# A change to a kernel

A Trainium2 kernel in Tile. Each change is traced through the code before it is run; then its result is given, and at the end why.

## The inputs

From the reference program:

~~~python
D_MODEL = 1024
BATCH = 1
SEQ = 1024
DEPTH = 1
D_CONV = D_MODEL
CONV_WIDTH = 3
HEAD_DIM = 64
HEADS_PER_GROUP = 8
DILATED_GROUPS = ((128, 1), (512, 4), (2048, 16))
N_ATTN_HEADS = HEADS_PER_GROUP * len(DILATED_GROUPS)
D_ATTN = N_ATTN_HEADS * HEAD_DIM
D_ATTN_OUT = HEADS_PER_GROUP * HEAD_DIM
BLOCK = 128
ROT_DIM = HEAD_DIM // 4
ROPE_THETA = 500000.0
PEER_HEADS = 8
PEER_N_KEYS = 128
PEER_N_EXPERTS = PEER_N_KEYS * PEER_N_KEYS
PEER_TOPK = 16
PEER_D_HALF = 128
PEER_D_QUERY = 2 * PEER_D_HALF
PEER_CHUNK = 128
RMS_EPS = 1e-6
kernel_name = "hybrid_gatedconv_dilatedattn_peer"
_drawn_inputs = setup_inputs
def setup_inputs(seed: int = 0) -> dict:
    key = jax.random.key(seed)
    ks = jax.random.split(key, 16)
    f32 = jnp.float32
    d_in = 3 * D_CONV + 3 * D_ATTN + 2 * D_MODEL
    x = jax.random.normal(ks[0], (BATCH, SEQ, D_MODEL), f32)
    offset = jax.random.randint(ks[1], (BATCH, 1), 0, 1024, dtype=jnp.int32)
    positions = (offset + jnp.arange(SEQ, dtype=jnp.int32)[None, :]).astype(jnp.int32)
    norm_mix = 1.0 + 0.01 * jax.random.normal(ks[2], (DEPTH, D_MODEL), f32)
    w_in = jax.random.normal(ks[3], (DEPTH, D_MODEL, d_in), f32) * D_MODEL ** -0.5
    conv_w = jax.random.normal(ks[4], (DEPTH, CONV_WIDTH, D_CONV), f32) * CONV_WIDTH ** -0.5
    w_conv_out = jax.random.normal(ks[5], (DEPTH, D_CONV, D_MODEL), f32) * D_CONV ** -0.5
    w_attn_out = jax.random.normal(ks[6], (DEPTH, D_ATTN_OUT, D_MODEL), f32) * D_ATTN_OUT ** -0.5
    gate_bias = 0.01 * jax.random.normal(ks[7], (DEPTH, 2, D_MODEL), f32)
    w_out = jax.random.normal(ks[8], (DEPTH, D_MODEL, D_MODEL), f32) * D_MODEL ** -0.5
    norm_ffn = 1.0 + 0.01 * jax.random.normal(ks[9], (DEPTH, D_MODEL), f32)
    peer_w_query = jax.random.normal(ks[10], (DEPTH, D_MODEL, PEER_HEADS * PEER_D_QUERY), f32) * D_MODEL ** -0.5
    peer_sub_keys = jax.random.normal(ks[11], (DEPTH, PEER_HEADS, 2, PEER_N_KEYS, PEER_D_HALF), f32) * PEER_D_HALF ** -0.5
    peer_down = jax.random.normal(ks[12], (DEPTH, PEER_N_EXPERTS, D_MODEL), f32) * D_MODEL ** -0.5
    peer_up = jax.random.normal(ks[13], (DEPTH, PEER_N_EXPERTS, D_MODEL), f32) * PEER_HEADS ** -0.5
    final_norm = 1.0 + 0.01 * jax.random.normal(ks[14], (D_MODEL,), f32)
    return {"x": x, "positions": positions, "norm_mix": norm_mix, "w_in": w_in,
            "conv_w": conv_w, "w_conv_out": w_conv_out, "w_attn_out": w_attn_out,
            "gate_bias": gate_bias, "w_out": w_out, "norm_ffn": norm_ffn,
            "peer_w_query": peer_w_query, "peer_sub_keys": peer_sub_keys,
            "peer_down": peer_down, "peer_up": peer_up, "final_norm": final_norm}
def setup_inputs(seed=0):
    import zlib
    import numpy as np
    out = dict(_drawn_inputs(seed))
    spreads = {}
    factors = {'norm_mix': 8.796,
     'gate_bias': 24.18,
     'norm_ffn': 200.0,
     'final_norm': 188.709,
     'w_attn_out': 4.257}
    for name, (base, spread) in spreads.items():
        noise = np.random.default_rng([zlib.crc32(name.encode()), seed]).standard_normal(out[name].shape)
        drawn = base * np.exp(spread * noise) if base else spread * noise
        out[name] = __import__('jax').numpy.asarray(drawn.astype(out[name].dtype))
    for name, factor in factors.items():
        out[name] = (out[name] * factor).astype(out[name].dtype)
    return out
~~~

## The kernel

This version passes the check below. Lines that stand in the diff are not repeated here, as marked.

~~~python
from contextlib import ExitStack
import concourse.bass as bass
import concourse.tile as tile
from concourse import mybir
from concourse.masks import make_identity
from concourse._compat import with_exitstack
F32 = mybir.dt.float32
F32R = mybir.dt.float32r
I32 = mybir.dt.int32
U32 = mybir.dt.uint32
AF = mybir.ActivationFunctionType
ALU = mybir.AluOpType
AX = mybir.AxisListType
PSUM = bass.MemoryType.PSUM
P = 128
T = 1024
TH = 512
D = 1024
KD = D // P
EPS = 1e-6
NEG = -1.0e30
LOW = -3.0e38
# ... lines 23 to 45 stand in the diff
        return m8.tile([P, 4, TH], F32R, tag="big", name=name)
    ident = const.tile([P, P], F32, name="ident")
    make_identity(nc, ident)
    ones = const.tile([P, P], F32, name="ones")
    V.memset(ones, 1.0)
    diff = const.tile([P, P], F32, name="diff")
    G.iota(diff, pattern=[[1, P]], base=0, channel_multiplier=-1, allow_small_or_imprecise_dtypes=True)
    band = const.tile([P, 2, P], F32, name="band")
    V.tensor_scalar(band[:, 0], diff, 0.0, NEG, op0=ALU.is_lt, op1=ALU.mult)
    V.tensor_scalar(band[:, 1], diff, 0.0, NEG, op0=ALU.is_gt, op1=ALU.mult)
    di = const.tile([P, P], I32, name="di")
    G.iota(di, pattern=[[1, P]], base=P, channel_multiplier=-1)
    V.tensor_scalar(di, di, 3, None, op0=ALU.bitwise_and)
    V.tensor_copy(diff, di)
    comb = const.tile([P, 2, P], F32, name="comb")
    V.tensor_scalar(comb[:, 0], diff, 0.0, NEG, op0=ALU.not_equal, op1=ALU.mult)
    V.tensor_tensor(comb[:, 1], comb[:, 0], band[:, 1], op=ALU.min)
    io16 = const.tile([P, 16], F32, name="io16")
    G.iota(io16, pattern=[[1, 16]], base=0, channel_multiplier=0, allow_small_or_imprecise_dtypes=True)
    sel = const.tile([8, 4, P], F32, name="sel")
    G.iota(sel, pattern=[[-2, 4], [-1, 2], [0, 64]], base=0, channel_multiplier=1,
           allow_small_or_imprecise_dtypes=True)
    V.tensor_scalar(sel, sel, 0.0, None, op0=ALU.is_equal)
    rc = const.tile([P, 2], F32, name="rc")
    nc.sync.dma_start(rc, rotc)
    nmix = const.tile([P, KD], F32, name="nmix")
    nc.sync.dma_start(nmix, norm_mix)
    cw = const.tile([P, KD, 3], F32, name="cw")
# ... lines 74 to 92 stand in the diff
        hi = wp.tile([P, n, D // n], F32R, tag="hi", name="hi")
        S.copy(hi, raw)
        lo = wp.tile([P, n, D // n], F32R, tag="lo", name="lo")
        G.tensor_tensor(lo, raw, hi.bitcast(F32), op=ALU.subtract)
        return hi, lo
    def mm3(ps, l, r, first, last):
        PE.matmul(ps, l[0], r[0], start=first, stop=False)
        PE.matmul(ps, l[0], r[1], start=False, stop=False)
        PE.matmul(ps, l[1], r[0], start=False, stop=last)
    def split(hi, lo, src, eng=None):
        S.copy(hi, src)
        (eng or V).tensor_tensor(lo, src, hi.bitcast(F32), op=ALU.subtract)
    def project(w, act, nk=KD):
        ps = pj.tile([P, TH], F32, tag="pj", name="ps")
        for k in range(nk):
            mm3(ps, (w[0][:, k], w[1][:, k]), (act[0][k // 4][:, k % 4], act[1][k // 4][:, k % 4]),
                k == 0, k == nk - 1)
        return ps
    def rstd_of(y, ss, t1):
        V.tensor_scalar(ss, ss, 1.0 / D, EPS, op0=ALU.mult, op1=ALU.add)
        S.sqrt(t1, ss)
        V.reciprocal(y, t1)
        V.tensor_tensor(t1, y, y, op=ALU.mult)
# ... lines 116 to 121 stand in the diff
        return t.rearrange("p (r i) -> p i r", r=4)
    def token_order(t, g):
        if g == 0:
            return t
        return t.rearrange("p (i r) -> p i r", r=4)
    def mixer(half):
        t0 = half * TH
        xh = [big("xh0"), big("xh1")]
        for a in range(2):
            nc.sync.dma_start(xh[a], xT[:, 4 * a:4 * a + 4, t0:t0 + TH])
        pss = pj.tile([P, TH], F32, tag="pj", name="pss")
        for k in range(KD):
            sq = w2k.tile([P, TH], F32, tag="t0", name="sq")
            S.activation(sq, xh[k // 4][:, k % 4], AF.Square)
            PE.matmul(pss, ones, sq, start=(k == 0), stop=(k == KD - 1))
        rs = w2k.tile([P, TH], F32, tag="Sn", bufs=1, name="rs")
        t1 = w2k.tile([P, TH], F32, tag="t1", name="t1")
        ss = w2k.tile([P, TH], F32, tag="t2", bufs=1, name="ss")
        V.tensor_copy(ss, pss)
        rstd_of(rs, ss, t1)
        uhi, ulo = [bigr("uhi0"), bigr("uhi1")], [bigr("ulo0"), bigr("ulo1")]
        for k in range(KD):
            u = w2k.tile([P, TH], F32, tag="t0", name="u")
            V.scalar_tensor_tensor(u, xh[k // 4][:, k % 4], nmix[:, k:k + 1], rs, op0=ALU.mult, op1=ALU.mult)
            split(uhi[k // 4][:, k % 4], ulo[k // 4][:, k % 4], u)
        U = (uhi, ulo)
        pi = w2k.tile([P, TH], I32, tag="t1", name="pi")
        nc.sync.dma_start(pi, pos[:, t0:t0 + TH].to_broadcast([P, TH]))
        ang = w2k.tile([P, TH], F32, tag="t2", bufs=1, name="ang")
        V.tensor_copy(ang, pi)
        V.tensor_scalar(ang, ang, rc[:, 0:1], None, op0=ALU.mult)
        nn = w2k.tile([P, TH], F32, tag="t1", name="nn")
        V.tensor_scalar(nn, ang, 0.15915494309189535, MAGIC, op0=ALU.mult, op1=ALU.add)
        V.tensor_scalar(nn, nn, MAGIC, None, op0=ALU.subtract)
        V.scalar_tensor_tensor(ang, nn, -TWO_PI_1, ang, op0=ALU.mult, op1=ALU.add)
        V.scalar_tensor_tensor(ang, nn, -TWO_PI_2, ang, op0=ALU.mult, op1=ALU.add)
        V.tensor_scalar(ang, ang, 3.1415925, -3.1415925, op0=ALU.min, op1=ALU.max)
        Sn = w2k.tile([P, TH], F32, tag="Sn", bufs=1, name="Sn")
        S.activation(Sn, ang, AF.Sin)
        V.tensor_scalar(Sn, Sn, rc[:, 1:2], None, op0=ALU.mult)
        ab = w2k.tile([P, TH], F32, tag="t1", name="ab")
        S.activation(ab, ang, AF.Abs)
        Cn = w2k.tile([P, TH], F32, tag="Cn", bufs=1, name="Cn")
        S.activation(Cn, ab, AF.Sin, bias=halfpi, scale=-1.0)
        swap = list(range(8, 16)) + list(range(8)) + list(range(16, 32))
        def rotate(dst, ps, g):
            raw = w2k.tile([P, TH], F32, tag="t0", name="rraw")
            S.copy(raw, ps)
            sw = w2k.tile([P, TH], F32, tag="t1", name="sw")
# ... lines 171 to 184 stand in the diff
                w = weights(w_v[g, k2], 2)
                for kk in range(2):
                    k = 2 * k2 + kk
                    for b in range(4):
                        def tok(u):
                            a = u[k // 4][:, k % 4]
                            if g == 0:
# ... lines 192 to 203 stand in the diff
            ll = sm.tile([P, 4, 8], F32, tag=f"ll{g}", bufs=1, name="ll")
# ... lines 205 to 210 stand in the diff
                    pr = slice(64 * e, 64 * e + 64)
                    vs = slice(64 * h, 64 * h + 64)
# ... lines 213 to 233 stand in the diff
                                               scalar=LOW, op0=ALU.add, op1=ALU.max, accum_out=mx[:, j:j + 1])
                    V.tensor_scalar(nm[:, b2:b2 + 2, h], mx, -0.125, None, op0=ALU.mult)
                    for j in range(2):
                        b = b2 + j
                        o = 0 if prev[j] else 1
                        S.activation(pm[:, j, o:], pm[:, j, o:], AF.Exp, bias=nm[:, b, h:h + 1], scale=0.125,
# ... lines 240 to 249 stand in the diff
                else:
                    S.copy(token_order(n_t[:, hp], g), natural(pvf, g))
            if half == 0:
                if g == 0:
                    G.tensor_copy(kprev, k_t[:, :, 3 * P:])
                    G.tensor_copy(vprev, v_t[:, 3])
                else:
                    nc.sync.dma_start(kv_d[g - 1, 0], k_t)
                    nc.sync.dma_start(kv_d[g - 1, 1], v_t)
        rws = []
        rbuf = [big("rbuf0"), big("rbuf1")]
        for g in range(3):
            pair = []
            for j in range(2):
                ps = psc.tile([P, TH], F32, tag="sc", name="pst")
                for b in range(4):
                    PE.transpose(ps[:8, b * P:b * P + P], stats[g][j][:, b], ident)
                rt = rbuf[j][:8, g]
                if g == 0:
                    V.tensor_copy(rt, ps[:8])
                else:
                    V.tensor_copy(token_order(rt, g), natural(ps[:8], g))
                pair.append(rt)
            rws.append(pair)
        low = rbuf[0][:8, 3]
        V.tensor_tensor(low, rws[0][0], rws[1][0], op=ALU.min)
        V.tensor_tensor(low, low, rws[2][0], op=ALU.min)
        den = rbuf[1][:8, 3]
        for g in range(3):
            a, l = rws[g]
            V.tensor_tensor(a, low, a, op=ALU.subtract)
            S.activation(a, a, AF.Exp)
            if g == 0:
                V.tensor_tensor(den, a, l, op=ALU.mult)
            else:
                V.tensor_tensor(l, a, l, op=ALU.mult)
                V.tensor_tensor(den, den, l, op=ALU.add)
        V.reciprocal(den, den)
        for g in range(3):
            V.tensor_tensor(rws[g][0], rws[g][0], den, op=ALU.mult)
        ohi, olo = bigr("ohi"), bigr("olo")
        for hp in range(4):
            acc = w2k.tile([P, TH], F32, tag="t0", name="oacc")
            for g in range(3):
                pb = psc.tile([P, TH], F32, tag="sc", name="pb")
                PE.matmul(pb, sel[:, hp], rws[g][0], start=True, stop=True)
                if g == 0:
                    V.tensor_tensor(acc, N[g][:, hp], pb, op=ALU.mult)
                else:
                    tt = w2k.tile([P, TH], F32, tag="t1", name="ott")
# ... lines 300 to 322 stand in the diff
        for c in range(KD):
            sg = []
            for j in range(2):
                pg = project(weights(w_proj[48 + 8 * j + c]), U)
                s1 = w2k.tile([P, TH], F32, tag="t0" if j == 0 else "t1", name="s1")
                S.activation(s1, pg, AF.Sigmoid, bias=gb[:, j, c:c + 1])
                sg.append(s1)
            py = project(weights(w_conv_out[c]), Y)
            dst = mg[c // 4][:, c % 4]
            V.tensor_tensor(dst, sg[0], py, op=ALU.mult)
            raw = wp.tile([P, 4, P], F32, tag="raw", name="rawa")
            nc.sync.dma_start(raw, w_attn_out[c])
            hi = wp.tile([P, 4, P], F32R, tag="hi", name="hia")
            lo = wp.tile([P, 4, P], F32R, tag="lo", name="loa")
            split(hi, lo, raw, G)
# ... lines 338 to 349 stand in the diff
            po = [pj.tile([P, TH], F32, tag="pj", name=f"po{tt}") for tt in range(4)]
            for k2 in range(4):
                w = weights(w_out[n, k2], 2)
                for kk in range(2):
                    k = 2 * k2 + kk
                    for tt in range(4):
# ... lines 356 to 373 stand in the diff
            for tt in range(4):
# ... lines 375 to 466 stand in the diff
                row = gt.tile([P, D], F32, tag="row", name="rowu")
# ... lines 468 to 483 stand in the diff
    from concourse.bass_utils import run_bass_kernel_spmd
    i = {n: np.asarray(a) for n, a in inputs.items()}
    x = i["x"][0]
    w_in = i["w_in"][0]
    proj = np.concatenate([w_in[:, :6144], w_in[:, 7680:]], axis=1)
    def chunks(w, k):
        return w.reshape(k, P, -1, P).transpose(2, 1, 0, 3)
    def moving(w):
        return w.reshape(4, 2, P, -1, TH).transpose(3, 0, 2, 1, 4)
    inv = np.array([1.0, 500000.0 ** -0.125, 500000.0 ** -0.25, 500000.0 ** -0.375, 500000.0 ** -0.5,
                    500000.0 ** -0.625, 500000.0 ** -0.75, 500000.0 ** -0.875], np.float32)
    rotc = np.zeros((P, 2), np.float32)
    for b in (0, 64):
        rotc[b:b + 8, 0] = inv
        rotc[b + 8:b + 16, 0] = inv
        rotc[b:b + 8, 1] = -1.0
        rotc[b + 8:b + 16, 1] = 1.0
    arrays = {
        "x": x,
        "xT": x.reshape(T, KD, P).transpose(2, 1, 0),
        "pos": i["positions"],
        "rotc": rotc,
        "norm_mix": i["norm_mix"].reshape(KD, P).T,
        "w_proj": chunks(proj, KD),
        "w_v": moving(w_in[:, 6144:7680]),
        "conv_w": i["conv_w"][0].reshape(3, KD, P).transpose(2, 1, 0),
        "w_conv_out": chunks(i["w_conv_out"][0], KD),
        "w_attn_out": chunks(i["w_attn_out"][0], 4),
        "gate_bias": i["gate_bias"][0].reshape(2, KD, P).transpose(2, 0, 1),
        "w_out": moving(i["w_out"][0]),
        "norm_ffn": i["norm_ffn"].reshape(1, D),
# ... lines 515 to 520 stand in the diff
    arrays = {f"in_{n}": np.ascontiguousarray(a) for n, a in arrays.items()}
    nc = bacc.Bacc("TRN2", target_bir_lowering=False, num_devices=1)
    args = [nc.dram_tensor(n, a.shape, mybir.dt.from_np(a.dtype), kind="ExternalInput").ap()
            for n, a in arrays.items()]
    out = nc.dram_tensor("out_0", (T, D), F32, kind="ExternalOutput").ap()
    with tile.TileContext(nc) as tc:
        hybrid_layer(tc, *args, out)
    r = run_bass_kernel_spmd(nc, [arrays], core_ids=[0])
    return r.results[0]["out_0"].reshape(1, T, D)
~~~

## The check

Each version is built for the chip and then run in the instruction-level simulator with its race detector on. The run must end, and the outputs must be finite and agree with the reference within bounds. A version can fail by a data race, a semaphore race, a deadlock, NaN or inf, wrong values, a read of memory that it has not written, or a refusal by the build. The simulator fills memory that was never written with NaN and refuses most reads of bytes that still belong to an earlier tile. Tile gives a tile its slot at its first write; tiles of one tag take their slots in the order in which the code first writes them, while other ready work may be reordered; a deadlock over slots is found when the kernel is built.

## Change 1, to the kernel above

~~~diff
--- before.py
+++ after.py
@@ -23,23 +23,29 @@
 TWO_PI_1 = 6.28125
 TWO_PI_2 = 1.935307179586476925286767e-3
 MAGIC = 12582912.0
+BIGS = 12
+ROWS = 4
+TC = 32
+NB = 4
+PACE = 1.95
 @with_exitstack
 def hybrid_layer(ctx, tc, x, xT, pos, rotc, norm_mix, w_proj, w_v, conv_w, w_conv_out, w_attn_out,
-                 gate_bias, w_out, norm_ffn, w_query, sub_keys, down, up, final_norm, out):
+                 gate_bias, w_out, norm_ffn, w_query, sub_keys, down, down_t, up, final_norm, out):
     nc = tc.nc
     V, S, G, PE = nc.vector, nc.scalar, nc.gpsimd, nc.tensor
     const = ctx.enter_context(tc.tile_pool(name="const", bufs=1))
-    m8 = ctx.enter_context(tc.tile_pool(name="m8", bufs=12))
+    m8 = ctx.enter_context(tc.tile_pool(name="m8", bufs=BIGS))
     wp = ctx.enter_context(tc.tile_pool(name="wp", bufs=2))
-    w2k = ctx.enter_context(tc.tile_pool(name="w2k", bufs=2))
-    sm = ctx.enter_context(tc.tile_pool(name="sm", bufs=2))
-    tk = ctx.enter_context(tc.tile_pool(name="tk", bufs=1))
-    gt = ctx.enter_context(tc.tile_pool(name="gt", bufs=4))
+    gt = ctx.enter_context(tc.tile_pool(name="gt", bufs=ROWS))
+    ex = ctx.enter_context(tc.tile_pool(name="ex", bufs=1))
     pj = ctx.enter_context(tc.tile_pool(name="pj", bufs=4, space=PSUM))
     psc = ctx.enter_context(tc.tile_pool(name="psc", bufs=2, space=PSUM))
     ppt = ctx.enter_context(tc.tile_pool(name="ppt", bufs=1, space=PSUM))
     ppv = ctx.enter_context(tc.tile_pool(name="ppv", bufs=1, space=PSUM))
     dram = ctx.enter_context(tc.tile_pool(name="dram", bufs=1, space=bass.MemoryType.DRAM))
+    mix = ExitStack()
+    w2k = mix.enter_context(tc.tile_pool(name="w2k", bufs=2))
+    sm = mix.enter_context(tc.tile_pool(name="sm", bufs=2))
     def big(name):
         return m8.tile([P, 4, TH], F32, tag="big", name=name)
     def bigr(name):
@@ -74,19 +80,22 @@
     nc.sync.dma_start(cw, conv_w)
     gb = const.tile([P, 2, KD], F32, name="gb")
     nc.sync.dma_start(gb, gate_bias)
-    nffn = const.tile([P, D], F32, name="nffn")
-    nc.sync.dma_start(nffn, norm_ffn.to_broadcast([P, D]))
-    nfin = const.tile([P, D], F32, name="nfin")
-    nc.sync.dma_start(nfin, final_norm.to_broadcast([P, D]))
     halfpi = const.tile([P, 1], F32, name="halfpi")
     V.memset(halfpi, 1.5707963267948966)
     carry = const.tile([P, KD, 2], F32, name="carry")
     V.memset(carry, 0.0)
-    kprev = const.tile([P, 4, P], F32, name="kprev")
-    vprev = const.tile([P, TH], F32, name="vprev")
+    iota = const.tile([P, P], F32, name="iota")
+    G.iota(iota, pattern=[[1, P]], base=0, channel_multiplier=0, allow_small_or_imprecise_dtypes=True)
+    kprev = sm.tile([P, 4, P], F32, bufs=1, name="kprev")
+    vprev = sm.tile([P, TH], F32, bufs=1, name="vprev")
     kv_d = dram.tile([2, 2, P, 4, TH], F32, name="kv_d")
     h1_d = dram.tile([T, D], F32, name="h1_d")
     u2_d = dram.tile([T, D], F32, name="u2_d")
+    g_d = dram.tile([TH // TC, P, P, TC], F32, name="g_d")
+    def row_scale(src):
+        g = wp.tile([P, D], F32, tag="raw", name="grow")
+        nc.sync.dma_start(g, src.to_broadcast([P, D]))
+        return g
     def weights(src, n=8):
         raw = wp.tile([P, n, D // n], F32, tag="raw", name="raw")
         nc.sync.dma_start(raw, src)
@@ -116,6 +125,9 @@
         V.tensor_tensor(t1, t1, ss, op=ALU.mult)
         V.tensor_scalar(t1, t1, -0.5, 1.5, op0=ALU.mult, op1=ALU.add)
         V.tensor_tensor(y, y, t1, op=ALU.mult)
+    def tokrow(tiles, tt):
+        return tiles[tt // 2].rearrange("p a b -> p (a b)")[:, (tt % 2) * D:(tt % 2) * D + D]
+    result = {}
     def natural(t, g):
         if g == 0:
             return t
@@ -171,14 +183,20 @@
             V.stream_shuffle(sw, raw, swap)
             G.tensor_tensor(sw, sw, Sn, op=ALU.mult)
             V.tensor_tensor(raw, raw, Cn, op=ALU.mult)
-            V.tensor_tensor(natural(dst, g), token_order(raw, g), token_order(sw, g), op=ALU.add)
+            for r, d in dst:
+                V.tensor_tensor(natural(d, g), token_order(raw[r], g), token_order(sw[r], g), op=ALU.add)
         N = []
         stats = []
         for g in range(3):
-            q_t, k_t = big("q_t"), big("k_t")
+            q_t, k_t = [big("q_t0"), big("q_t1")], big("k_t")
+            for e in range(2):
+                G.memset(q_t[e][64 - 64 * e:128 - 64 * e], 0.0)
             for hp in range(4):
-                rotate(q_t[:, hp], project(weights(w_proj[24 + 4 * g + hp]), U), g)
-                rotate(k_t[:, hp], project(weights(w_proj[36 + 4 * g + hp]), U), g)
+                rotate([(slice(64 * e, 64 * e + 64), q_t[e][64 * e:64 * e + 64, hp]) for e in range(2)],
+                       project(weights(w_proj[24 + 4 * g + hp]), U), g)
+                yield 6.0
+                rotate([(slice(0, P), k_t[:, hp])], project(weights(w_proj[36 + 4 * g + hp]), U), g)
+                yield 6.0
             v_t = big("v_t")
             pv4 = [pj.tile([P, TH], F32, tag="pj", name=f"pv{b}") for b in range(4)]
             for k2 in range(4):
@@ -192,12 +210,9 @@
                                 return a[:, b * P:b * P + P]
                             return a.rearrange("p (i r) -> p r i", r=4)[:, b]
                         mm3(pv4[b], (tok(uhi), tok(ulo)), (w[0][:, kk], w[1][:, kk]), k == 0, k == KD - 1)
+                yield 5.3
             for b in range(4):
                 S.copy(v_t[:, b], pv4[b])
-            if half == 1 and g > 0:
-                kp, vp = big("kp"), big("vp")
-                nc.sync.dma_start(kp, kv_d[g - 1, 0])
-                nc.sync.dma_start(vp, kv_d[g - 1, 1])
             n_t = big("n_t")
             N.append(n_t)
             nm = sm.tile([P, 4, 8], F32, tag=f"nm{g}", bufs=1, name="nm")
@@ -205,6 +220,11 @@
             stats.append((nm, ll))
             mask = comb if g == 2 else band
             for hp in range(4):
+                if half == 1 and g > 0:
+                    kp = sm.tile([P, TH], F32, tag="kp", name="kp")
+                    vp = sm.tile([P, 4, P], F32, tag="vp", name="vp")
+                    nc.sync.dma_start(kp, kv_d[g - 1, 0, :, hp])
+                    nc.sync.dma_start(vp, kv_d[g - 1, 1, :, :, hp * P:hp * P + P])
                 pv = ppv.tile([P, 4, P], F32, tag="pv", name="pv")
                 for b2, e in ((0, 0), (0, 1), (2, 0), (2, 1)):
                     h = 2 * hp + e
@@ -213,21 +233,21 @@
                     prev = []
                     for b in (b2, b2 + 1):
                         if g > 0:
-                            prev.append((kp[pr, hp, b * P:b * P + P], vp[:, b, vs]) if half else None)
+                            prev.append((kp[:, b * P:b * P + P], vp[:, b, 64 * e:64 * e + 64]) if half else None)
                         elif b > 0:
-                            prev.append((k_t[pr, hp, (b - 1) * P:b * P], v_t[:, b - 1, vs]))
+                            prev.append((k_t[:, hp, (b - 1) * P:b * P], v_t[:, b - 1, vs]))
                         else:
-                            prev.append((kprev[pr, hp], vprev[:, vs]) if half else None)
+                            prev.append((kprev[:, hp], vprev[:, vs]) if half else None)
                     sc = psc.tile([P, 2, 2, P], F32, tag="sc", name="sc")
-                    pm = sm.tile([P, 2, 2, P], F32, tag="pm", bufs=3, name="pm")
+                    pm = sm.tile([P, 2, 2, P], F32, tag="pm", bufs=2, name="pm")
                     mx = sm.tile([P, 2], F32, tag="mx", bufs=3, name="mx")
                     pt = ppt.tile([P, 2, 2, P], F32, tag="pt", name="pt")
                     pts = sm.tile([P, 2, 2, P], F32, tag="pts", name="pts")
                     for j in range(2):
                         bs = slice((b2 + j) * P, (b2 + j) * P + P)
                         if prev[j]:
-                            PE.matmul(sc[:, j, 0], q_t[pr, hp, bs], prev[j][0], start=True, stop=True)
-                        PE.matmul(sc[:, j, 1], q_t[pr, hp, bs], k_t[pr, hp, bs], start=True, stop=True)
+                            PE.matmul(sc[:, j, 0], q_t[e][:, hp, bs], prev[j][0], start=True, stop=True)
+                        PE.matmul(sc[:, j, 1], q_t[e][:, hp, bs], k_t[:, hp, bs], start=True, stop=True)
                     for j in range(2):
                         o = 0 if prev[j] else 1
                         V.tensor_tensor_reduce(out=pm[:, j, o:], in0=sc[:, j, o:], in1=mask[:, o:], scale=1.0,
@@ -240,10 +260,11 @@
                                      accum_out=ll[:, b, h:h + 1])
                         for c in range(o, 2):
                             PE.transpose(pt[:, j, c], pm[:, j, c], ident)
-                        V.tensor_copy(pts[:, j, o:], pt[:, j, o:])
+                        S.copy(pts[:, j, o:], pt[:, j, o:])
                         if prev[j]:
                             PE.matmul(pv[pr, b], prev[j][1], pts[:, j, 0], start=True, stop=False)
                         PE.matmul(pv[pr, b], v_t[:, b, vs], pts[:, j, 1], start=not prev[j], stop=True)
+                yield 6.0 * (1 + half) / 2
                 pvf = pv.rearrange("p b i -> p (b i)")
                 if g == 0:
                     S.copy(n_t[:, hp], pvf)
@@ -300,23 +321,25 @@
                     V.tensor_tensor(tt, N[g][:, hp], pb, op=ALU.mult)
                     V.tensor_tensor(acc, acc, tt, op=ALU.add)
             split(ohi[:, hp], olo[:, hp], acc)
+            yield 3.0
         yhi, ylo = [bigr("yhi0"), bigr("yhi1")], [bigr("ylo0"), bigr("ylo1")]
         for c in range(KD):
             pc = project(weights(w_proj[8 + c]), U)
             cg = w2k.tile([P, TH], F32, tag="t0", name="cg")
             S.copy(cg, pc)
             px = project(weights(w_proj[16 + c]), U)
-            z = w2k.tile([P, TH + 2], F32, tag="z", name="z")
+            z = w2k.tile([P, TH + 2], F32, tag="z", bufs=1, name="z")
             V.tensor_copy(z[:, 0:2], carry[:, c])
             V.tensor_tensor(z[:, 2:], cg, px, op=ALU.mult)
             V.tensor_copy(carry[:, c], z[:, TH:])
             cv = w2k.tile([P, TH], F32, tag="t1", name="cv")
-            V.tensor_scalar(cv, z[:, 0:TH], cw[:, c, 0:1], None, op0=ALU.mult)
+            S.activation(cv, z[:, 0:TH], AF.Copy, scale=cw[:, c, 0:1])
             V.scalar_tensor_tensor(cv, z[:, 1:TH + 1], cw[:, c, 1:2], cv, op0=ALU.mult, op1=ALU.add)
             V.scalar_tensor_tensor(cv, z[:, 2:TH + 2], cw[:, c, 2:3], cv, op0=ALU.mult, op1=ALU.add)
             pb = project(weights(w_proj[c]), U)
             V.tensor_tensor(cv, cv, pb, op=ALU.mult)
             split(yhi[c // 4][:, c % 4], ylo[c // 4][:, c % 4], cv)
+            yield 15.8
         Y = (yhi, ylo)
         O = ([ohi], [olo])
         mg = [big("mg0"), big("mg1")]
@@ -338,12 +361,11 @@
             pa = project((hi, lo), O, 4)
             V.tensor_tensor(sg[1], sg[1], pa, op=ALU.mult)
             V.tensor_tensor(dst, dst, sg[1], op=ALU.add)
+            yield 18.4
         mhi, mlo = [bigr("mhi0"), bigr("mhi1")], [bigr("mlo0"), bigr("mlo1")]
         for k in range(KD):
             split(mhi[k // 4][:, k % 4], mlo[k // 4][:, k % 4], mg[k // 4][:, k % 4])
         h1 = [big("h10"), big("h11")]
-        def tokrow(tiles, tt):
-            return tiles[tt // 2].rearrange("p a b -> p (a b)")[:, (tt % 2) * D:(tt % 2) * D + D]
         for tt in range(4):
             nc.sync.dma_start(tokrow(h1, tt), x[t0 + tt * P:t0 + tt * P + P])
         for n in range(2):
@@ -356,18 +378,21 @@
                         ts = slice(tt * P, tt * P + P)
                         mm3(po[tt], (mhi[k // 4][:, k % 4, ts], mlo[k // 4][:, k % 4, ts]),
                             (w[0][:, kk], w[1][:, kk]), k == 0, k == KD - 1)
+                yield 5.3
             for tt in range(4):
                 d = tokrow(h1, tt)[:, n * TH:n * TH + TH]
                 V.tensor_tensor(d, d, po[tt], op=ALU.add)
         u2 = [big("u20"), big("u21")]
+        nffn = row_scale(norm_ffn)
         for tt in range(4):
             hrow, urow = tokrow(h1, tt), tokrow(u2, tt)
             st = sm.tile([P, 3], F32, tag="st", name="st")
             S.activation(urow, hrow, AF.Square, accum_out=st[:, 0:1])
             rstd_of(st[:, 1:2], st[:, 0:1], st[:, 2:3])
             V.scalar_tensor_tensor(urow, hrow, st[:, 1:2], nffn, op0=ALU.mult, op1=ALU.mult)
-            nc.sync.dma_start(h1_d[t0 + tt * P:t0 + tt * P + P], hrow)
-            nc.sync.dma_start(u2_d[t0 + tt * P:t0 + tt * P + P], urow)
+            if half == 0:
+                nc.sync.dma_start(h1_d[t0 + tt * P:t0 + tt * P + P], hrow)
+                nc.sync.dma_start(u2_d[t0 + tt * P:t0 + tt * P + P], urow)
         vhi, vlo = [bigr("vhi0"), bigr("vhi1")], [bigr("vlo0"), bigr("vlo1")]
         for k in range(KD):
             ps = pj.tile([P, TH], F32, tag="pj", name="pst2")
@@ -375,92 +400,117 @@
                 PE.transpose(ps[:, tt * P:tt * P + P], tokrow(u2, tt)[:, k * P:k * P + P], ident)
             split(vhi[k // 4][:, k % 4], vlo[k // 4][:, k % 4], ps)
         U2 = (vhi, vlo)
-        top = m8.tile([P, 2, 4, 16, 16], F32, tag="big", name="top")
-        tv, ti = top[:, 0], top[:, 1].bitcast(U32)
+        yield 4.0
+        res = m8.tile([P, 4, 4, 8, 16], F32, tag="big", name="res")
         for h8 in range(2):
             skr = wp.tile([P, 8, P], F32, tag="raw", name="skr")
             nc.sync.dma_start(skr, sub_keys[h8])
             sk = m8.tile([P, 2, 8, P], F32R, tag="big", name="sk")
             skh, skl = sk[:, 0], sk[:, 1]
             split(skh, skl, skr, G)
-            for c8 in range(8):
-                hc = 8 * h8 + c8
-                pq = project(weights(w_query[hc]), U2)
-                qh = w2k.tile([P, TH], F32R, tag="qh", name="qh")
-                ql = w2k.tile([P, TH], F32R, tag="ql", name="ql")
-                split(qh, ql, pq)
-                pk = psc.tile([P, 4, P], F32, tag="sc", name="pk")
+            for h4 in range(4):
+                h = 4 * h8 + h4
+                tv = sm.tile([P, 2, 4, 16], F32, tag="tv", name="tv")
+                ti = sm.tile([P, 2, 4, 16], U32, tag="ti", name="ti")
+                for c in range(2):
+                    pq = project(weights(w_query[2 * h + c]), U2)
+                    qh = w2k.tile([P, TH], F32R, tag="qh", name="qh")
+                    ql = w2k.tile([P, TH], F32R, tag="ql", name="ql")
+                    split(qh, ql, pq)
+                    pk = psc.tile([P, 4, P], F32, tag="sc", name="pk")
+                    for tt in range(4):
+                        ts = slice(tt * P, tt * P + P)
+                        mm3(pk[:, tt], (qh[:, ts], ql[:, ts]), (skh[:, 2 * h4 + c], skl[:, 2 * h4 + c]), True, True)
+                    s_sb = w2k.tile([P, 4, P], F32, tag="t0", name="s_sb")
+                    S.copy(s_sb, pk)
+                    for tt in range(4):
+                        s = s_sb[:, tt]
+                        s2 = sm.tile([P, P], F32, tag="s2", name="s2")
+                        V.max(tv[:, c, tt, 0:8], s)
+                        V.max_index(ti[:, c, tt, 0:8], tv[:, c, tt, 0:8], s)
+                        V.match_replace(s2, tv[:, c, tt, 0:8], s, LOW)
+                        V.max(tv[:, c, tt, 8:16], s2)
+                        V.max_index(ti[:, c, tt, 8:16], tv[:, c, tt, 8:16], s2)
+                    yield 6.6
+                wk = m8.tile([P, 2, 4, 16, 16], F32, tag="big", name="wk")
+                cand, cnd2 = wk[:, 0], wk[:, 1]
+                V.tensor_tensor(cand, tv[:, 0, :, :, None].to_broadcast([P, 4, 16, 16]),
+                                tv[:, 1, :, None, :].to_broadcast([P, 4, 16, 16]), op=ALU.add)
+                best = res[:, 0, :, h]
+                bp = sm.tile([P, 4, 16], U32, tag="bp", name="bp")
                 for tt in range(4):
-                    ts = slice(tt * P, tt * P + P)
-                    mm3(pk[:, tt], (qh[:, ts], ql[:, ts]), (skh[:, c8], skl[:, c8]), True, True)
-                s_sb = w2k.tile([P, 4, P], F32, tag="t0", name="s_sb")
-                S.copy(s_sb, pk)
-                for tt in range(4):
-                    s = s_sb[:, tt]
-                    s2 = sm.tile([P, P], F32, tag="s2", name="s2")
-                    V.max(tv[:, tt, hc, 0:8], s)
-                    V.max_index(ti[:, tt, hc, 0:8], tv[:, tt, hc, 0:8], s)
-                    V.match_replace(s2, tv[:, tt, hc, 0:8], s, LOW)
-                    V.max(tv[:, tt, hc, 8:16], s2)
-                    V.max_index(ti[:, tt, hc, 8:16], tv[:, tt, hc, 8:16], s2)
-        idxs, gates = [], []
+                    cf, c2 = cand[:, tt].rearrange("p a b -> p (a b)"), cnd2[:, tt].rearrange("p a b -> p (a b)")
+                    V.max(best[:, tt, 0:8], cf)
+                    V.max_index(bp[:, tt, 0:8], best[:, tt, 0:8], cf)
+                    V.match_replace(c2, best[:, tt, 0:8], cf, LOW)
+                    V.max(best[:, tt, 8:16], c2)
+                    V.max_index(bp[:, tt, 8:16], best[:, tt, 8:16], c2)
+                tif = sm.tile([P, 2, 4, 16], F32, tag="tif", bufs=1, name="tif")
+                V.tensor_copy(tif, ti)
+                pab = sm.tile([P, 2, 4, 16], U32, tag="pab", bufs=1, name="pab")
+                V.tensor_scalar(pab[:, 0], bp, 4, None, op0=ALU.logical_shift_right)
+                V.tensor_scalar(pab[:, 1], bp, 15, None, op0=ALU.bitwise_and)
+                paf = sm.tile([P, 2, 4, 16], F32, tag="paf", bufs=1, name="paf")
+                V.tensor_copy(paf, pab)
+                for c in range(2):
+                    eq = wk[:, c].rearrange("p a b c -> p (a b) c")
+                    V.tensor_tensor(eq, paf[:, c].rearrange("p a b -> p (a b)")[:, :, None].to_broadcast([P, 64, 16]),
+                                    io16[:, None, :].to_broadcast([P, 64, 16]), op=ALU.is_equal)
+                    G.tensor_tensor(wk[:, c], wk[:, c], tif[:, c, :, None, :].to_broadcast([P, 4, 16, 16]), op=ALU.mult)
+                    V.tensor_reduce(res[:, 1 + c, :, h], wk[:, c], AX.X, ALU.add)
+        picks = []
         for tt in range(4):
-            wk = m8.tile([P, 4, TH], F32, tag="big", name="wk")
-            w4 = wk.rearrange("p a (b h k) -> p a b h k", b=4, k=16)
-            best, bpos = w4[:, 0, 0], w4[:, 0, 1].bitcast(U32)
-            idf = w4[:, 0, 2]
-            tif, paf = w4[:, 1, 0:2], w4[:, 1, 2:4]
-            pab, e12 = w4[:, 2, 0:2].bitcast(U32), w4[:, 2, 2:4]
-            cand = wk[:, 3, 0:256].rearrange("p (a b) -> p a b", a=16)
-            cf, c2 = wk[:, 3, 0:256], wk[:, 3, 256:512]
-            eq = c2.rearrange("p (a b) -> p a b", a=16)
-            vv = tv[:, tt].rearrange("p (h c) k -> p h c k", c=2)
-            for h in range(8):
-                V.tensor_tensor(cand, vv[:, h, 0, :, None].to_broadcast([P, 16, 16]),
-                                vv[:, h, 1, None, :].to_broadcast([P, 16, 16]), op=ALU.add)
-                V.max(best[:, h, 0:8], cf)
-                V.max_index(bpos[:, h, 0:8], best[:, h, 0:8], cf)
-                V.match_replace(c2, best[:, h, 0:8], cf, LOW)
-                V.max(best[:, h, 8:16], c2)
-                V.max_index(bpos[:, h, 8:16], best[:, h, 8:16], c2)
-            V.tensor_copy(tif, ti[:, tt].rearrange("p (h c) k -> p c h k", c=2))
-            V.tensor_scalar(pab[:, 0], bpos, 4, None, op0=ALU.logical_shift_right)
-            V.tensor_scalar(pab[:, 1], bpos, 15, None, op0=ALU.bitwise_and)
-            V.tensor_copy(paf, pab)
-            for c in range(2):
-                for h in range(8):
-                    V.tensor_tensor(eq, paf[:, c, h, :, None].to_broadcast([P, 16, 16]),
-                                    io16[:, None, :].to_broadcast([P, 16, 16]), op=ALU.is_equal)
-                    V.tensor_tensor(eq, eq, tif[:, c, h, None, :].to_broadcast([P, 16, 16]), op=ALU.mult)
-                    V.tensor_reduce(e12[:, c, h], eq, AX.X, ALU.add)
-            V.scalar_tensor_tensor(idf, e12[:, 0], 128.0, e12[:, 1], op0=ALU.mult, op1=ALU.add)
-            idx = tk.tile([P, P], I32, tag="idx", bufs=5, name="idx")
-            V.tensor_copy(idx, idf.rearrange("p a b -> p (a b)"))
-            gate = tk.tile([P, 8, 16], F32, tag="gate", bufs=5, name="gate")
-            V.tensor_tensor(gate, best, best[:, :, 0:1].to_broadcast([P, 8, 16]), op=ALU.subtract)
-            S.activation(gate, gate, AF.Exp)
-            gs = tk.tile([P, 8], F32, tag="gs", name="gs")
-            V.tensor_reduce(gs, gate, AX.X, ALU.add)
+            gate = res[:, 0, tt]
+            V.tensor_tensor(res[:, 3, tt], gate, gate[:, :, 0:1].to_broadcast([P, 8, 16]), op=ALU.subtract)
+            gs = sm.tile([P, 8], F32, tag="gs", name="gs")
+            if half == 0:
+                ge = ex.tile([P, 8, 16], F32, tag="ge", bufs=4, name="ge")
+            else:
+                ge = sm.tile([P, 8, 16], F32, tag="geb", name="geb")
+            S.activation(ge, res[:, 3, tt], AF.Exp)
+            V.tensor_reduce(gs, ge, AX.X, ALU.add)
             V.reciprocal(gs, gs)
-            V.tensor_tensor(gate, gate, gs[:, :, None].to_broadcast([P, 8, 16]), op=ALU.mult)
-            idxs.append(idx)
-            gates.append(gate.rearrange("p a b -> p (a b)"))
-        return idxs, gates
-    def experts(half, idxs, gates):
+            V.tensor_tensor(ge, ge, gs[:, :, None].to_broadcast([P, 8, 16]), op=ALU.mult)
+            gf = ge.rearrange("p a b -> p (a b)")
+            if half == 0:
+                idf = sm.tile([P, 8, 16], F32, tag="idf", bufs=1, name="idf")
+                V.scalar_tensor_tensor(idf, res[:, 1, tt], 128.0, res[:, 2, tt], op0=ALU.mult, op1=ALU.add)
+                idx = ex.tile([P, P], I32, tag="idx", bufs=4, name="idx")
+                V.tensor_copy(idx, idf.rearrange("p a b -> p (a b)"))
+                picks.append((idx, gf))
+            else:
+                if tt == 0:
+                    sTs = m8.tile([P, 4, 3, P], F32, tag="big", name="sTs")
+                sT = sTs[:, tt]
+                for j, src in enumerate((res[:, 1, tt], res[:, 2, tt], ge)):
+                    ps = psc.tile([P, P], F32, tag="sc", name="ps_t")
+                    PE.transpose(ps, src.rearrange("p a b -> p (a b)"), ident)
+                    S.copy(sT[:, j], ps)
+                picks.append(sT)
+        result[half] = (picks, h1, U2)
+    def finish(acc, r, junk, st):
+        nfin = row_scale(final_norm)
+        S.activation(junk, acc, AF.Square, accum_out=st[:, 0:1])
+        rstd_of(st[:, 1:2], st[:, 0:1], st[:, 2:3])
+        V.scalar_tensor_tensor(acc, acc, st[:, 1:2], nfin, op0=ALU.mult, op1=ALU.mult)
+        nc.sync.dma_start(out[r], acc)
+    def experts():
+        picks = result[0][0]
         for tt in range(4):
-            r = slice(half * TH + tt * P, half * TH + tt * P + P)
-            idx, gate = idxs[tt], gates[tt]
-            ut = tk.tile([P, D], F32, tag="ut", bufs=1, name="ut")
+            r = slice(tt * P, tt * P + P)
+            idx, gate = picks[tt]
+            ut = ex.tile([P, D], F32, tag="ut", name="ut")
             nc.sync.dma_start(ut, u2_d[r])
-            acc = tk.tile([P, D], F32, tag="acc", bufs=1, name="acc")
+            acc = ex.tile([P, D], F32, tag="acc", name="acc")
             nc.sync.dma_start(acc, h1_d[r])
-            a = tk.tile([P, P], F32, tag="a", bufs=2, name="a")
+            a = ex.tile([P, P], F32, tag="a", name="a")
             for e in range(P):
                 row = gt.tile([P, D], F32, tag="row", name="row")
                 G.indirect_dma_start(out=row, out_offset=None, in_=down,
                                      in_offset=bass.IndirectOffsetOnAxis(ap=idx[:, e:e + 1], axis=0))
                 V.tensor_tensor_reduce(out=row, in0=row, in1=ut, scale=1.0, scalar=0.0, op0=ALU.mult,
                                        op1=ALU.add, accum_out=a[:, e:e + 1])
+                yield
             S.activation(a, a, AF.Gelu)
             V.tensor_tensor(a, a, gate, op=ALU.mult)
             for e in range(P):
@@ -468,16 +518,89 @@
                 G.indirect_dma_start(out=row, out_offset=None, in_=up,
                                      in_offset=bass.IndirectOffsetOnAxis(ap=idx[:, e:e + 1], axis=0))
                 V.scalar_tensor_tensor(acc, row, a[:, e:e + 1], acc, op0=ALU.mult, op1=ALU.add)
-            st = sm.tile([P, 3], F32, tag="st2", name="st2")
-            S.activation(ut, acc, AF.Square, accum_out=st[:, 0:1])
-            rstd_of(st[:, 1:2], st[:, 0:1], st[:, 2:3])
-            V.scalar_tensor_tensor(acc, acc, st[:, 1:2], nfin, op0=ALU.mult, op1=ALU.mult)
-            nc.sync.dma_start(out[r], acc)
-    ra = mixer(0)
-    with tc.high_priority():
-        experts(0, *ra)
-    rb = mixer(1)
-    experts(1, *rb)
+                yield
+            st = ex.tile([P, 3], F32, tag="st", name="st")
+            finish(acc, r, ut, st)
+    def dense():
+        picks, h1, U2 = result[1]
+        mix.close()
+        den = ctx.enter_context(tc.tile_pool(name="den", bufs=2))
+        NG = P // NB
+        gas = {}
+        def hidden(q):
+            ga = big("ga")
+            for ii in range(NB):
+                ps = project(weights(down_t[NB * q + ii]), U2)
+                S.activation(ga[:, ii], ps, AF.Gelu)
+                yield 5.3
+            gas[q] = ga
+        yield from hidden(0)
+        n = 0
+        for c in range(TH // TC):
+            stg = [den.tile([P, 32, TC], F32, tag="stg", bufs=4, name="stg") for _ in range(4)]
+            for t4 in range(TC // 4):
+                ps = psc.tile([P, 4, P], F32, tag="sc", name="psg")
+                for t in range(4):
+                    k = c * TC + t4 * 4 + t
+                    sT, kk = picks[k // P], k % P
+                    a = den.tile([P, P], F32, tag="oa", bufs=3, name="oa")
+                    b = den.tile([P, P], F32, tag="ob", bufs=3, name="ob")
+                    i1, i2, gv = (sT[:, j, kk:kk + 1] for j in range(3))
+                    V.tensor_scalar(a, iota, i1, gv, op0=ALU.is_equal, op1=ALU.mult)
+                    (G if t == 3 else V).tensor_scalar(b, iota, i2, None, op0=ALU.is_equal)
+                    PE.matmul(ps[:, t], b, a, start=True, stop=True)
+                for w in range(4):
+                    S.copy(stg[w][:, :, t4 * 4:t4 * 4 + 4], ps[:, :, 32 * w:32 * w + 32].rearrange("p t i -> p i t"))
+                yield 2.0
+            for w in range(4):
+                nc.sync.dma_start(g_d[c, :, 32 * w:32 * w + 32], stg[w])
+        for q in range(NG):
+            if q + 1 < NG:
+                yield from hidden(q + 1)
+            gg = m8.tile([P, TH // TC, NB, TC], F32, tag="big", name="gg")
+            nc.sync.dma_start(gg, g_d[:, :, NB * q:NB * q + NB].rearrange("c j i t -> j c i t"))
+            ga = gas.pop(q)
+            hh, hl = bigr("hh"), bigr("hl")
+            for ii in range(NB):
+                v = ga[:, ii].rearrange("p (c t) -> p c t", t=TC)
+                V.tensor_tensor(v, v, gg[:, :, ii], op=ALU.mult)
+                split(hh[:, ii], hl[:, ii], ga[:, ii])
+            for n in range(2):
+                us = []
+                for ii in range(NB):
+                    raw = wp.tile([P, TH], F32, tag="raw", name="rawu")
+                    nc.sync.dma_start(raw, up[(NB * q + ii) * P:(NB * q + ii + 1) * P, n * TH:n * TH + TH])
+                    uh = den.tile([P, TH], F32R, tag="uh", bufs=5, name="uh")
+                    ul = den.tile([P, TH], F32R, tag="ul", bufs=5, name="ul")
+                    split(uh, ul, raw, G)
+                    us.append((uh, ul))
+                for tt in range(4):
+                    ts = slice(tt * P, tt * P + P)
+                    ps = pj.tile([P, TH], F32, tag="pj", name="psu")
+                    for ii in range(NB):
+                        mm3(ps, (hh[:, ii, ts], hl[:, ii, ts]), us[ii], ii == 0, ii == NB - 1)
+                    d = tokrow(h1, tt)[:, n * TH:n * TH + TH]
+                    V.tensor_tensor(d, d, ps, op=ALU.add)
+                    yield 2.6
+        for tt in range(4):
+            st = den.tile([P, 3], F32, tag="st", name="st")
+            junk = den.tile([P, D], F32, tag="stg", bufs=4, name="junk")
+            finish(tokrow(h1, tt), slice(TH + tt * P, TH + tt * P + P), junk, st)
+    for _ in mixer(0):
+        pass
+    side = experts()
+    left = 1024
+    clock = 0.0
+    def main():
+        yield from mixer(1)
+        yield from dense()
+    for cost in main():
+        clock += cost
+        while left and clock > (1024 - left) * PACE:
+            left -= 1
+            next(side)
+    for _ in side:
+        pass
 def kernel(**inputs):
     import numpy as np
     import concourse.bacc as bacc
@@ -515,6 +638,7 @@
         "w_query": chunks(i["peer_w_query"][0], KD),
         "sub_keys": i["peer_sub_keys"][0].reshape(2, 8, P, P).transpose(0, 3, 1, 2),
         "down": i["peer_down"][0],
+        "down_t": i["peer_down"][0].reshape(P, P, KD, P).transpose(0, 3, 2, 1),
         "up": i["peer_up"][0],
         "final_norm": i["final_norm"].reshape(1, D),
     }
~~~

### Trace

1. Hunks in order.
 - Header: constants, the `down_t` argument, `m8` 12 slots, `gt` 4, new `ex`. `w2k` and `sm` move into `mix`, opened last.
 - Constants: `nffn` and `nfin` become `row_scale` tiles of tag `raw`; `iota` and `g_d` [16,128,128,32] are new; `kprev`/`vprev` move to `sm`.
 - `tokrow` moves out of the mixer, and `result` is new.
 - Attention: two zero-padded `q_t`, per-`hp` `kp`/`vp`, K=128 scores, `pm` at 2 slots, `pts` copied on Scalar, yields.
 - Conv: `z` at 1 slot, first tap as `AF.Copy` with pointer scale.
 - FFN norm: `h1_d`/`u2_d` written for half 0 only.
 - PEER selection: per-head `tv`, `ti`, `wk`, one `res` per half; half 1 transposes into `sTs`.
 - `experts` becomes a generator; `dense` and the driver are new; the host adds `down_t`.

2. SBUF space, in bytes per partition, padded to 32.
 - `const`: five 512 tiles (ident, ones, diff, di, iota), band 1024, comb 1024, sel 2048, small ones 384 = 7040.
 - `m8` 12×8192 = 98304. `wp` 6×4096 = 24576. `gt` 16384.
 - `ex`: ge 2048, idx 2048, ut 4096, acc 4096, a 512, st 32 = 12832.
 - `w2k`: t0 4096, t1 4096, t2/Sn/Cn 6144, z 2080, qh and ql 8192 = 24608.
 - `sm`: kprev/vprev 4096, nm/ll 768, kp/vp 8192, pm 4096, mx 96, pts 4096, st 64, tv/ti/s2 3072, bp 512, tif/pab/paf 1536, gs 64, geb 1024, idf 512 = 28128.
 - The total is 211872. The Trainium skill (SBUF) gives 224 − 16 = 208 KiB = 212992. It fits, with about 1,000 left. In `dense`, 159136 plus `den` (stg 16384, oa/ob 3072, uh/ul 20480, st 64 = 40000) is 199136.

3. PSUM: `pj` 4, `psc` 2, `ppt` 1, `ppv` 1 make 8 banks. `psg` is [P,4,P], 2 KiB. `pv4` and `po` hold all four `pj` slots across yields; does `experts` take a `pj` tile there? It uses no PSUM at all, so no wait can close on itself.

4. `m8` slots by program order.
 - g=0: U 4, q 2, k, v, n = 9. g=1: 10. g=2: 4+2+5 = 11, since `kp`/`vp` left this pool.
 - Merge: U 4, N 3, rbuf 2, ohi/olo = 11.
 - Conv and gates: U 4, O 2, Y 4, `mg` 2 = 12, exactly the pool.
 - Then mhi/mlo and mg 6; h1 2 and m 4; h1, u2, v = 8; h1 2, U2 4, res, sk, wk = 9.
 - Dense at q=0: h1 2, U2 4, ga0, ga1, gg, hh, hl = 11, `sTs` finished. At q=31 no further `hidden` runs.
 No point asks for a thirteenth, and half 0's h1 and U2 have no later accessors.

5. Zero padding. For e=0 `q_t[e][64 - 64 * e:128 - 64 * e]` is rows 64:128; for e=1 rows 0:64. `rotate` writes 64e:64e+64 for each hp. All 128 rows are therefore written before `PE.matmul(sc[:, j, 1], q_t[e][:, hp, bs], k_t[:, hp, bs], ...)`. The other head's finite keys meet zeros. `raw[r]` and `sw[r]` both start at 0 or both at 64, the same quadrant.

6. Previous blocks. `kv_d[g - 1, 0, :, hp]` is the old `kp[:, hp]`. For V, column 64h = 128hp + 64e, so `vp[:, b, 64 * e:64 * e + 64]` of the slice at `hp * P` is the same data. In half 0 g>0 `prev` is None, and `pts[:, j, 0]` is neither written nor read. `kprev` is filled in half 0, g=0, before half 1 reads it, and `mix` closes after mixer(1).

7. `S.copy(pts[:, j, o:], pt[:, j, o:])` reads PSUM on Scalar, which is allowed; `pt` is one tile, so the bank is serialized against the transposes. `AF.Copy` with a [P,1] scale fits the ScalarE form scale·in+bias. `z` with one slot is read by V and S before the next c writes it.

8. Selection shapes. `res` is 4·4·8·16 = 2048 floats, one slot. `wk[:, 0]` as cand is dead once the maxima are taken, so eq for c=0 may overwrite it; eq for c=1 overwrites cnd2 after the last `max_index`. Broadcast `tif[:, c, :, None, :]` needs three free dims; is that too many? The Trainium skill's DVE page describes the tensor_tensor layout as three 3-D patterns, and partitions come separately, so it fits. Index = 128·i1 + i2 as before.

9. `ge` and `idx` in half 0: four of each live, four slots. `geb` with two slots is read by its transpose within its own tt. `sTs` is 4·3·128·4 = 6144 bytes in an 8192 slot.

10. Dense meaning. `sT[:, j, kk]` holds, per slot on partitions, i1, i2 and gate of token kk. `b.T @ a` gives [i2, i1], with duplicates summed. `g_d[c, j, i, t]` receives `stg[w]`, laid out [j, i, t]: t4=0 fills columns 0:4, t4=7 fills 28:32, so all are written. `down_t[i]` is [p, k, j]; `project` gives rows j, columns token. `up[(NB*q+ii)*P...]` is rows i·128+j. The products match expert i·128+j; q=31 reaches i=127. The four start=True matmuls of `psg` use disjoint columns and none accumulates later. The result lands on `h1`, the residual.

11. `gg` reads DRAM that earlier DMAs wrote. Could it run early? `g_d` is a `dram` tile, so Tile orders it after those writes. Its (i t) run of 128 floats merges, leaving three dims against a contiguous destination.

12. Slots in dense. `uh`/`ul` hold four live of five; the second of the next set waits for the previous set's matmuls, all earlier in program order. `oa`/`ob` feed one matmul each. `stg`: four per chunk, released by their DMAs; `junk` is 4096 bytes too.

13. Interleaving. `finish` inside `next(side)` takes a `raw` tile. Does main hold one over a yield? Each `weights` result is spent before its yield, and `nffn` is last read before `yield 4.0`. Experts yield 4·256 = 1024 times; `left` stops at 1024 calls, so no StopIteration, and the closing `for` runs the last `finish`. Experts touch neither `sm` nor `w2k` after `mix.close()`; `st` is from `ex`. `mix` was opened last, so the `den` pool may take its space, and Tile orders reuse.

14. Half 1 rows of `h1_d`/`u2_d` are no longer written; is anyone reading them? `experts` reads `slice(tt * P, ...)`, 0 to 511 only. Final rows TH+tt·128 come from `tokrow(h1, tt)`. Output rows are covered once each.

15. Weighing. No certain fault stands. The tightest points are the roughly 1,000 spare bytes, the exact twelve slots at `mg`, and `G` doing a pointer `is_equal`, on which the Trainium skill does not say. The riskiest new access is the `gg` read of `g_d`, closed by its being a tracked `dram` tile. The forecast is a pass.

Verdict before the run: it passes the check (chance of passing: 80 in 100).

### Result

The version passed the check.

## Why change 1 passed

A near version deadlocked:

~~~text
DeadlockException: Deadlock detected!
Tile z_10098 (needed by I-10099, InstTensorCopy from kernel.py::331) is waiting for a slot of tag 'z' (without tag= or offset=, a tile's tag is its name) of pool 'w2k' (bufs=1); all of that tag's slots are held by z_9952.
Tile acc_11878 (needed by I-11879, InstDMACopy from kernel.py::504) is waiting for a slot of tag 'acc' (without tag= or offset=, a tile's tag is its name) of pool 'ex' (bufs=1); all of that tag's slots are held by acc_6533.
[cut]
~~~

From that version to this one (the hunks that bear on the fault; one other is left out):

~~~diff
--- before.py
+++ after.py
@@ -214,8 +214,4 @@
             for b in range(4):
                 S.copy(v_t[:, b], pv4[b])
-            if half == 1 and g > 0:
-                kp, vp = big("kp"), big("vp")
-                nc.sync.dma_start(kp, kv_d[g - 1, 0])
-                nc.sync.dma_start(vp, kv_d[g - 1, 1])
             n_t = big("n_t")
             N.append(n_t)
@@ -225,4 +221,9 @@
             mask = comb if g == 2 else band
             for hp in range(4):
+                if half == 1 and g > 0:
+                    kp = sm.tile([P, TH], F32, tag="kp", name="kp")
+                    vp = sm.tile([P, 4, P], F32, tag="vp", name="vp")
+                    nc.sync.dma_start(kp, kv_d[g - 1, 0, :, hp])
+                    nc.sync.dma_start(vp, kv_d[g - 1, 1, :, :, hp * P:hp * P + P])
                 pv = ppv.tile([P, 4, P], F32, tag="pv", name="pv")
                 for b2, e in ((0, 0), (0, 1), (2, 0), (2, 1)):
@@ -445,10 +446,10 @@
                     V.max(best[:, tt, 8:16], c2)
                     V.max_index(bp[:, tt, 8:16], best[:, tt, 8:16], c2)
-                tif = sm.tile([P, 2, 4, 16], F32, tag="tif", name="tif")
+                tif = sm.tile([P, 2, 4, 16], F32, tag="tif", bufs=1, name="tif")
                 V.tensor_copy(tif, ti)
-                pab = sm.tile([P, 2, 4, 16], U32, tag="pab", name="pab")
+                pab = sm.tile([P, 2, 4, 16], U32, tag="pab", bufs=1, name="pab")
                 V.tensor_scalar(pab[:, 0], bp, 4, None, op0=ALU.logical_shift_right)
                 V.tensor_scalar(pab[:, 1], bp, 15, None, op0=ALU.bitwise_and)
-                paf = sm.tile([P, 2, 4, 16], F32, tag="paf", name="paf")
+                paf = sm.tile([P, 2, 4, 16], F32, tag="paf", bufs=1, name="paf")
                 V.tensor_copy(paf, pab)
                 for c in range(2):
@@ -473,5 +474,5 @@
             gf = ge.rearrange("p a b -> p (a b)")
             if half == 0:
-                idf = sm.tile([P, 8, 16], F32, tag="idf", name="idf")
+                idf = sm.tile([P, 8, 16], F32, tag="idf", bufs=1, name="idf")
                 V.scalar_tensor_tensor(idf, res[:, 1, tt], 128.0, res[:, 2, tt], op0=ALU.mult, op1=ALU.add)
                 idx = ex.tile([P, P], I32, tag="idx", bufs=4, name="idx")
~~~

The easiest place to break is pool `m8`, twelve slots of tag `big`. In half 1 at g=2, `uhi`/`ulo` hold four (the conv projections read them later), the two earlier `n_t` two, `q_t` two, `k_t` and `v_t` two. With `kp, vp = big("kp"), big("vp")` the count is 12 before `n_t = big("n_t")`, the thirteenth. No slot can free: `kp`, `vp`, `q_t`, `k_t` and `v_t` are still to be read by the attention of the later `hp`, which waits for the one slot of `ppv`, and `pv` of the first `hp` holds that slot until it is copied into `n_t`. In this version `kp` and `vp` come from `sm` per `hp`, so g=2 needs 11; the peak is exactly 12 at `mg`.

The message names only `z` and `acc`; the `big` line is not among those printed. Likely, `z_9952` is held because the conv work that fills and reads it takes slots of `t0` and `t1` behind the merge (`oacc`, `ott`), which needs that `n_t`, and `acc_6533` because its remaining work queues behind main for shared slots.

The move adds 8192 bytes to `sm`. With `tif`, `pab`, `paf` and `idf` at `bufs=1` the total is 211872 against about 208 KiB; at two slots each it would be 213920, too much (not run). The slot count is from the code; that a tile waits until a slot of its tag frees is in the message. The build found the cycle, so that version gave no program.

The trace in hindsight. The forecast was right. Step 4 decided it: it counted g=2 at 11 "since `kp`/`vp` left this pool" and the peak at 12 with `mg`. Step 2's sum of 211872, about 1,000 bytes under the limit of about 208 KiB, recounts correctly and shows that the moved tiles fit. The pass settles, for build and simulator, the open doubt in step 15 on `G` with a pointer `is_equal`; it says nothing about the chip.

To carry over. When a change pads or doubles tiles in a shared one-tag pool, count live tiles at every stage of the later loop trips, including branches such as `half == 1 and g > 0`, and where tiles move to another pool, re-add that pool's bytes.
